# A change to a kernel

A Trainium2 kernel in raw Bass for eight cores. Each change is traced through the code before it is run; then its result is given, and at the end why.

## The inputs

From the reference program:

~~~python
D_MODEL = 1024
BATCH = 4
SEQ = 4096
DEPTH = 1
CTX_LEN = 256
GRID_W = 64
D_ATTN = 512
N_HEADS_A = 8
HEAD_DIM = D_ATTN // N_HEADS_A
D_CONV = D_MODEL - D_ATTN
CONV_WIDTH = 31
NA_ROWS = 8
NA_COLS = 16
Q_BLOCK_COLS = 16
K_BLOCK_COLS = Q_BLOCK_COLS + NA_COLS
D_FF = 2816
FFN_CONV_WIDTH = 3
EPS = 1e-6
ATTN_SCALE = HEAD_DIM ** -0.5
SPLITS = [D_ATTN, 2 * D_ATTN, 3 * D_ATTN, 3 * D_ATTN + D_CONV]
kernel_name = 'hybrid_natten_conformer_dit_layer'
def setup_inputs(seed: int = 0) -> dict:
    key = jax.random.key(seed)
    ks = jax.random.split(key, 20)
    D = D_MODEL
    n_in = 3 * D_ATTN + 2 * D_CONV
    def nrm(k, shape, scale):
        return jax.random.normal(k, shape, jnp.float32) * scale
    return {
        'x': nrm(ks[0], (BATCH, SEQ, D), 1.0),
        'c': nrm(ks[1], (BATCH, D), 1.0),
        'ctx': nrm(ks[2], (BATCH, CTX_LEN, D), 1.0),
        'c_ctx': nrm(ks[3], (D,), 1.0),
        'w_mod': nrm(ks[4], (DEPTH, D, 6 * D), D ** -0.5),
        'b_mod': nrm(ks[5], (DEPTH, 6 * D), 0.02),
        'g_norm1': 1.0 + nrm(ks[6], (DEPTH, D), 0.05),
        'w_in': nrm(ks[7], (DEPTH, D, n_in), D ** -0.5),
        'rpb': nrm(ks[8], (DEPTH, N_HEADS_A, 2 * NA_ROWS - 1, 2 * NA_COLS - 1), 0.5),
        'conv_w': nrm(ks[9], (DEPTH, CONV_WIDTH, D_CONV), CONV_WIDTH ** -0.5),
        'conv_b': nrm(ks[10], (DEPTH, D_CONV), 0.02),
        'ln_g': 1.0 + nrm(ks[11], (DEPTH, D_CONV), 0.05),
        'ln_b': nrm(ks[12], (DEPTH, D_CONV), 0.02),
        'w_out': nrm(ks[13], (DEPTH, D, D), D ** -0.5),
        'g_norm2': 1.0 + nrm(ks[14], (DEPTH, D), 0.05),
        'w_up': nrm(ks[15], (DEPTH, D, 2 * D_FF), D ** -0.5),
        'ffn_conv_w': nrm(ks[16], (DEPTH, FFN_CONV_WIDTH, 2 * D_FF), FFN_CONV_WIDTH ** -0.5),
        'ffn_conv_b': nrm(ks[17], (DEPTH, 2 * D_FF), 0.02),
        'w_down': nrm(ks[18], (DEPTH, D_FF, D), D_FF ** -0.5),
        'g_final': 1.0 + nrm(ks[19], (D,), 0.05),
    }
~~~

## The kernel

This version passes the check below. Parts that the changes do not touch are left out, as marked.

~~~python
import numpy as np
from contextlib import ExitStack
import concourse.bass as bass
import concourse.mybir as mybir
from concourse.bass_utils import run_bass_kernel_spmd
F32 = mybir.dt.float32
BF16 = mybir.dt.bfloat16
AF = mybir.ActivationFunctionType
ALU = mybir.AluOpType
D = 1024
NT = 19
NOWN = 16
NQ = 17
TOK = NT * 128
NQT = NQ * 128
DFF = 2816
NFC = 22
EPS = 1e-6
FF_GROUPS = [4, 4, 4, 4, 3, 3]
GSTART = [sum(FF_GROUPS[:i]) for i in range(6)]
GMAX = 4
FF_BLOCKS = [(0, 410), (410, 410), (820, 410), (1230, 410), (1640, 408)]
NTAB = 13
GROUPS = [(0, 2), (2, 4), (6, 4), (10, 4), (14, 3), (17, 2)]
GATES = (8, 9, 10, 11, 20, 21, 22, 23)
CN = 512
CBLOCKS = [(2048, 16)] + [(b * CN, CN) for b in range(4)]
UB = CN + 28
UW = 15 + NQT + 1
H2W = 2 + NOWN * 128
NFRONT = NT + 2
ETAB = [(h, t0, n) for h in range(8) for (t0, n) in ((0, 7), (7, 6))]
class Engine:
    def __init__(self, e):
        self.e = e
        self.seen = {}
    def wait_ge(self, sem, count):
        if count > self.seen.get(id(sem), 0):
            self.e.wait_ge(sem, count)
            self.seen[id(sem)] = count
class Region:
    def __init__(self, lo, hi):
        self.cur, self.hi = lo, hi
    def take(self, size):
        off = (self.cur + 31) // 32 * 32
        assert off + size <= self.hi, (off, size, self.hi)
        self.cur = off + size
        return off
def front_tiles(g):
    if g == len(GROUPS):
        return [NT, NT + 1]
    return list(range(GROUPS[g][0], GROUPS[g][0] + GROUPS[g][1]))
def group_of(i):
    return next(g for g in range(len(GROUPS) + 1) if i in front_tiles(g))
def nq_of(g):
    t0, n = GROUPS[g]
    return max(0, min(n * 128, (NQ - t0) * 128))
def schedule():
# ... lines 59 to 77 left out
        def tick():
            return later.pop(0) if later else []
        out += tick()
        for ch in range(4):
# ... lines 82 to 107 left out
    for t in range(NOWN):
        out += [("op", t), ("n2a", t + 1)]
        if t == 0:
            out += [("n2b", 0)]
        if t == 1:
            out += [("n2c", 0)]
        if t == 11:
            out += [("dscale", 0)]
        if t >= 1:
            out += [("n2b", t)]
        if t >= 3:
            out += [("n2c", t - 2)]
    out += [("n2b", 16), ("n2c", 14), ("n2c", 15), ("n2c", 16)]
    pend = []
    for gi, n in enumerate(FF_GROUPS):
        done = 0
        for bi, (o0, no) in enumerate(FF_BLOCKS):
            out += [("up", gi, bi, i) for i in range(n)]
            out += pend
            if bi == 0 and gi + 1 < len(FF_GROUPS):
                out += [("load", gi + 1)]
            if bi == 3 and gi + 1 < len(FF_GROUPS):
                out += [("dscale", gi + 1)]
            pend = [("down", gi, t) for t in range(done, (o0 + no) // 128)]
            done = (o0 + no) // 128
    out += pend + [("last",)]
    return out
def pv_steps(m):
    qt, h = m // 8, m % 8
    return [("pv", m)] + ([("ynorm", qt, h // 4)] if h in (3, 7) else []) + ([("yfin", qt - 1)] if h == 2 and qt else [])
def keys_of(qt):
    kts = list(range(max(0, qt - 2), max(qt + 2, 3) + 1))
    return kts, len(kts), 0 if qt == 0 else (4 if qt == 1 else 8)
def blocks_of_tile(t):
    return [bi for bi, (o0, no) in enumerate(FF_BLOCKS) if o0 < (t + 1) * 128 and o0 + no > t * 128]
def build():
    nc = bass.Bass("TRN2", target_bir_lowering=False)
    def din(name, shape):
        return nc.dram_tensor(name, list(shape), F32, kind="ExternalInput").ap()
# ... lines 147 to 168 left out
    out_d = nc.dram_tensor("out", [NOWN * 128, D], F32, kind="ExternalOutput").ap()
# ... lines 170 to 173 left out
    with ExitStack() as top:
        def sem(name):
            return top.enter_context(nc.semaphore(name))
        def sb(region, name, shape, dt):
            size = int(np.prod(shape[1:])) * (2 if dt == BF16 else 4)
            return nc.alloc_sbuf_tensor_at("sb_" + name, list(shape), dt, offset=region.take(size))
        LO, HI = 16512, 229344
        C_END = LO + 10752
        Y_END = C_END + 34816
        K_END = Y_END + 78400
        XM_END = Y_END + 65536
        H2_END = XM_END + 32800
        E_LO = HI - (26624 + 3584 + 64)
        W_LO = HI - (3 * GMAX * 2048 + 96)
# ... lines 188 to 195 left out
        gt2b = sb(r, "gt2b", [128, D], F32)
        fcw = sb(r, "fcw", [128, 44, 3], F32)
# ... lines 198 to 201 left out
        lngT = sb(r, "lngT", [128, 4], F32)
        lnbT = sb(r, "lnbT", [128, 4], F32)
        epsT = sb(r, "epsT", [128, 1], F32)
        r = Region(Y_END, K_END)
        kT = sb(r, "kT", [128, 4, TOK], BF16)
        qT = sb(r, "qT", [128, 4, NQT], BF16)
        vaug = sb(r, "vaug", [128, NT, 8 * 65], BF16)
        U_LO = (r.cur + 31) // 32 * 32
# ... lines 210 to 214 left out
        BST_LO = (r.cur + 31) // 32 * 32
# ... lines 216 to 258 left out
        xm = sb(r, "xm", [128, NOWN, D], F32)
# ... lines 260 to 262 left out
        wupg, wupv, wdn = [None, None], [None, None], [None, None]
        wupg[0] = sb(r, "wupg0", [128, 8, GMAX * 128], BF16)
        wupv[0] = sb(r, "wupv0", [128, 8, GMAX * 128], BF16)
        wdn[0] = sb(r, "wdn0", [128, GMAX, D], BF16)
# ... lines 267 to 274 left out
        wupv[1] = sb(r, "wupv1", [128, 8, GMAX * 128], BF16)
        wdn[1] = sb(r, "wdn1", [128, GMAX, D], BF16)
        gfb = sb(r, "gfb", [128, D], F32)
        ot = [sb(r, f"ot{i}", [128, D], F32) for i in range(3)]
        sq3 = sb(r, "sq3", [128, D], BF16)
        ssq3 = [sb(r, f"ssq3{i}", [128, 1], F32) for i in range(3)]
        rst3 = [sb(r, f"rst3{i}", [128, 1], F32) for i in range(3)]
        r = Region(C_END, Y_END)
        hid = sb(r, "hid", [128, GMAX, NOWN * 128], BF16)
        gl = [sb(r, f"gl{i}", [128, 412], F32) for i in range(2)]
        vl = [sb(r, f"vl{i}", [128, 412], F32) for i in range(2)]
        sl = [sb(r, f"sl{i}", [128, 412], F32) for i in range(2)]
        PSBIG = top.enter_context(nc.psum_tensor("psbig", [128, 8 * 512], F32))
        PS = [PSBIG[:, i * 512:(i + 1) * 512] for i in range(8)]
# ... lines 289 to 295 left out
        d_upg = [sem(f"d_upg{i}") for i in range(2)]
        d_upv = [sem(f"d_upv{i}") for i in range(2)]
        d_dn = [sem(f"d_dn{i}") for i in range(2)]
        d_ot = [sem(f"d_ot{i}") for i in range(3)]
        d_acc = [sem(f"d_acc{i}") for i in range(8)]
        p_mod, p_row, p_tr, p_k, p_q, p_g, p_a, p_v, p_kc, p_vc = [
            sem("p_" + n) for n in ("mod", "row", "tr", "k", "q", "g", "a", "v", "kc", "vc")]
        p_cv, p_s1, p_s2, p_qk, p_pv, p_fin, p_hx, p_op, p_n2, p_ug, p_uv, p_dn = [
            sem("p_" + n) for n in ("cv", "s1", "s2", "qk", "pv", "fin", "hx", "op", "n2", "ug", "uv", "dn")]
        a_c, a_cr, a_ssq, a_std, a_q, a_sg, a_v, a_etab = [
            sem("a_" + n) for n in ("c", "cr", "ssq", "std", "q", "sg", "v", "etab")]
        a_cv, a_sqb, a_rsd, a_yc, a_ex, a_ssq2, a_std2, a_xn2, a_hh = [
            sem("a_" + n) for n in ("cv", "sqb", "rsd", "yc", "ex", "ssq2", "std2", "xn2", "hh")]
        a_gl, a_vl, a_sl, a_ot, a_ssq3, a_std3 = [sem("a_" + n) for n in ("gl", "vl", "sl", "ot", "ssq3", "std3")]
        v_init, v_mod, v_A1, v_A2, v_gt, v_rst, v_xn, v_hm, v_h, v_k, v_u, v_kc, v_vc = [
            sem("v_" + n) for n in ("init", "mod", "A1", "A2", "gt", "rst", "xn", "hm", "h", "k", "u", "kc", "vc")]
        v_w4, v_cvb, v_ln, v_ws, v_qb, v_q0, v_pb, v_rec, v_on, v_yT = [
            sem("v_" + n) for n in ("w4", "cvb", "ln", "ws", "qb", "q0", "pb", "rec", "on", "yT")]
        v_h20, v_xh, v_xm, v_rst2, v_hm2, v_h2, v_ds = [sem("v_" + n) for n in ("h20", "xh", "xm", "rst2", "hm2", "h2", "ds")]
        v_g1, v_gl, v_v1, v_vl, v_ot, v_rst3, v_fin = [sem("v_" + n) for n in ("g1", "gl", "v1", "vl", "ot", "rst3", "fin")]
        g_qb, g_hid = sem("g_qb"), sem("g_hid")
        ORDER = schedule()
        NTH = {}
        TOTAL = {}
        for step in ORDER:
# ... lines 321 to 323 left out
        USES = []
        for step in ORDER:
# ... lines 326 to 329 left out
        EMPTIED = {"k": v_k, "q": a_q, "gate": a_sg, "u": v_u, "v": a_v, "kc": v_kc, "vc": v_vc}
        def proj_bank(use):
            n = USES.index(use)
            if n < 4:
                return PS[1 + n % 4], None, 0
            old = USES[n - 4]
            return PS[1 + n % 4], EMPTIED[old[0]], NTH[old if old[0] != "gate" else ("u",) + old[1:]]
        def h_buf(g):
            return hT[(g + 1) % 2]
        def last_read_h(g):
            return p_v, NTH[("v", GROUPS[g][0] + GROUPS[g][1] - 1)]
        def u4_landed(b):
            return 256 * (b // 2 + 1)
        def qk_banks(n):
            return ((0, 1), (2, 3), (6, 7))[n % 3]
        def down_banks(t):
            return 4 + (2 * t) % 4
        def up_nth(gi, bi):
            return NTH[("up", gi, bi, FF_GROUPS[gi] - 1)]
        TUP = TOTAL["up"]
        N_ACC = 5 * NOWN
        def acc_landed(m):
            return d_acc[m % 8], 16 * (m // 8 + 1)
        def pe():
            q, T = Engine(nc.tensor), nc.tensor
            def project(use, n, lhs, rhs, done):
                ps, emptied, count = proj_bank(use)
                if emptied is not None:
                    q.wait_ge(emptied, count)
                for kc in range(8):
                    mm = T.matmul(ps[:, 0:n], lhs(kc), rhs(kc), start=(kc == 0), stop=(kc == 7))
                mm.then_inc(done, 1)
            for step in ORDER:
                kind = step[0]
# ... lines 364 to 509 left out
                elif kind == "n2c":
# ... lines 511 to 516 left out
                    else:
# ... lines 518 to 521 left out
                        for kc in range(8):
                            mm = T.transpose(tps[:, kc * 128:(kc + 1) * 128], xn2[(i - 1) % 4][:, kc * 128:(kc + 1) * 128], ident[:])
                    mm.then_inc(p_n2, 1)
                elif kind == "up":
                    gi, bi, i = step[1:]
# ... lines 527 to 529 left out
                    if n < 2:
                        q.wait_ge(v_xm, NOWN)
                    q.wait_ge(v_h20, 1)
                    q.wait_ge(v_h2, min((o0 + no) // 128, NOWN - 1) + 1)
                    q.wait_ge(d_upg[s], 16 * (gi // 2 + 1))
                    if o0 + no == NOWN * 128:
                        q.wait_ge(a_hh, 8)
                    q.wait_ge(v_gl, n - 1)
                    for kc in range(8):
                        mm = T.matmul(PS[bg][:, 0:no + 2], wupg[s][:, kc, i * 128:(i + 1) * 128],
                                      h2T[:, kc, o0:o0 + no + 2], start=(kc == 0), stop=(kc == 7))
                    mm.then_inc(p_ug, 1)
                    q.wait_ge(d_upv[s], 16 * (gi // 2 + 1))
                    q.wait_ge(v_vl, n - 1)
                    for kc in range(8):
                        mm = T.matmul(PS[bg + 1][:, 0:no + 2], wupv[s][:, kc, i * 128:(i + 1) * 128],
                                      h2T[:, kc, o0:o0 + no + 2], start=(kc == 0), stop=(kc == 7))
                    mm.then_inc(p_uv, 1)
                elif kind == "down":
# ... lines 549 to 551 left out
                    if m < 2:
                        q.wait_ge(v_hm2, NOWN)
                    q.wait_ge(g_hid, up_nth(gi, blocks_of_tile(t)[-1]))
                    q.wait_ge(v_ds, gi + 1)
                    if m - 2 < N_ACC:
                        q.wait_ge(a_ot, m - 1)
                    else:
                        q.wait_ge(v_ot, m - 1 - N_ACC)
                    for half in range(2):
                        for i in range(n):
                            mm = T.matmul(PS[b0 + half][:, :], hid[:, i, t * 128:(t + 1) * 128],
                                          wdn[s][:, i, half * 512:(half + 1) * 512], start=(i == 0), stop=(i == n - 1))
                    mm.then_inc(p_dn, 1)
        def act():
            q, A = Engine(nc.scalar), nc.scalar
            q.wait_ge(d_c, 160)
            A.activation(ccb[:], cc[:], AF.Silu).then_inc(a_c, 1)
            A.activation(crep[:], cc[:, :, 0:1].broadcast_to([128, 8, 128]), AF.Silu).then_inc(a_cr, 1)
            for step in ORDER:
                kind = step[0]
                if kind == "norm":
                    i = step[1]
                    q.wait_ge(v_init, 2)
                    q.wait_ge(d_xt[i % 2], 16 * (i // 2 + 1))
                    A.activation(sqj[:], xt[i % 2][:], AF.Square, accum_out=ssq[i % 2][:]).then_inc(a_ssq, 1)
                    q.wait_ge(a_ssq, i + 1)
                    q.wait_ge(v_xn, i - 1)
                    A.activation(rst[i % 2][:], ssq[i % 2][:], AF.Sqrt, bias=epsT[:, 0:1], scale=1.0 / D).then_inc(a_std, 1)
                elif kind == "etab" and step[1] >= 1:
                    k = step[1] - 1
# ... lines 582 to 584 left out
                elif kind == "q":
                    g, ch = step[1:]
                    n, c0 = nq_of(g), GROUPS[g][0] * 128
                    q.wait_ge(p_q, NTH[step])
                    A.mul(qT[:, ch, c0:c0 + n], proj_bank(step)[0][:, 0:n], 0.125).then_inc(a_q, 1)
                elif kind == "u":
                    g, ch = step[1:]
                    n = nq_of(g)
                    q.wait_ge(p_g, NTH[step])
                    q.wait_ge(v_u, NTH[step] - 2)
                    A.activation(sg[ch % 2][:, 0:n], proj_bank(("gate", g, ch))[0][:, 0:n], AF.Sigmoid).then_inc(a_sg, 1)
                elif kind == "v":
                    t = step[1]
                    q.wait_ge(v_init, 3)
                    q.wait_ge(p_v, NTH[step])
                    A.copy(vaug[:, t, :].rearrange("p (h e) -> p h e", e=65)[:, :, 0:64],
                           proj_bank(step)[0].rearrange("p (h e) -> p h e", e=64)).then_inc(a_v, 1)
                elif kind == "conv":
# ... lines 603 to 606 left out
                    q.wait_ge(v_cvb, 4 * (b - 1) + c + 1)
                    A.activation(cv[:, c, 0:n], ps[:, 0:n], AF.Identity, bias=cbT[:, c:c + 1]).then_inc(a_cv, 1)
                    q.wait_ge(p_s2, b)
                    A.activation(sqb[:, c, 0:n], ps[:, 0:n], AF.Square, bias=cbT[:, c:c + 1]).then_inc(a_sqb, 1)
                elif kind == "convln":
                    b = step[1]
                    tok0, n = CBLOCKS[b]
                    q.wait_ge(v_ln, 12 * b + 3)
                    A.activation(rsd[:, 0:n], rsd[:, 0:n], AF.Sqrt, bias=epsT[:, 0:1]).then_inc(a_rsd, 1)
                    for c in range(4):
                        q.wait_ge(v_ln, 12 * b + 6 + 2 * c)
# ... lines 618 to 640 left out
                elif kind == "n2b":
# ... lines 642 to 645 left out
                    q.wait_ge(v_rst2, i + 1)
                    A.activation(xn2[k][0:npart, :], src, AF.Copy, scale=rst2[k][0:npart, 0:1]).then_inc(a_xn2, 1)
                elif kind == "n2c" and step[1] == 0:
                    q.wait_ge(p_n2, 1)
                    for kc in range(8):
                        A.activation(h2T[:, kc, H2W - 1:H2W], PS[7][:, kc:kc + 1], AF.Identity,
                                     bias=SH2[:, kc:kc + 1], scale=A2[:, kc:kc + 1]).then_inc(a_hh, 1)
                elif kind == "up":
                    gi, bi, i = step[1:]
# ... lines 655 to 657 left out
                    if n == 0:
                        q.wait_ge(p_op, NOWN)
                    A.activation(gl[k][:, 0:no], PS[2 * k][:, 1:1 + no], AF.Identity, bias=fcb[:, j:j + 1],
                                 scale=fcw[:, j, 1:2]).then_inc(a_gl, 1)
                    q.wait_ge(p_uv, n + 1)
                    q.wait_ge(g_hid, n - 1)
                    A.activation(vl[k][:, 0:no], PS[2 * k + 1][:, 1:1 + no], AF.Identity, bias=fcb[:, NFC + j:NFC + j + 1],
                                 scale=fcw[:, NFC + j, 1:2]).then_inc(a_vl, 1)
                    q.wait_ge(v_gl, n + 1)
                    A.activation(sl[k][:, 0:no], gl[k][:, 0:no], AF.Silu).then_inc(a_sl, 1)
                elif kind == "down":
                    gi, t = step[1:]
                    m = NTH[step] - 1
                    b0 = down_banks(t) * 512
                    if gi + 1 < len(FF_GROUPS):
                        q.wait_ge(p_dn, m + 1)
                        if m == 0:
                            q.wait_ge(p_n2, 17)
                        if m >= 3:
                            q.wait_ge(*acc_landed(m - 3))
                        A.copy(ot[m % 3][:], PSBIG[:, b0:b0 + 1024]).then_inc(a_ot, 1)
                    else:
                        q.wait_ge(v_ot, t + 1)
                        A.activation(sq3[:], ot[t % 3][:], AF.Square, accum_out=ssq3[t % 3][:]).then_inc(a_ssq3, 1)
                        q.wait_ge(a_ssq3, t + 1)
                        q.wait_ge(v_fin, t - 2)
                        A.activation(rst3[t % 3][:], ssq3[t % 3][:], AF.Sqrt, bias=epsT[:, 0:1], scale=1.0 / D).then_inc(a_std3, 1)
        def dve():
            q, V = Engine(nc.vector), nc.vector
            V.memset(ones[:], 1.0).then_inc(v_init, 1)
            V.memset(epsT[:], EPS).then_inc(v_init, 1)
            V.memset(vaug[:], 1.0).then_inc(v_init, 1)
            V.memset(vcaug[:], 1.0).then_inc(v_init, 1)
            V.memset(uT[:, :, 0:15], 0.0).then_inc(v_init, 1)
            def finish(t):
                q.wait_ge(a_std3, t + 1)
                V.reciprocal(rst3[t % 3][:], rst3[t % 3][:]).then_inc(v_rst3, 1)
                q.wait_ge(v_rst3, t + 1)
                q.wait_ge(d_gf, 16)
                V.scalar_tensor_tensor(ot[t % 3][:], ot[t % 3][:], rst3[t % 3][:, 0:1], gfb[:], ALU.mult, ALU.mult).then_inc(v_fin, 1)
            for step in ORDER:
                kind = step[0]
                if kind == "mod" and step[1] in GATES:
# ... lines 701 to 703 left out
                    q.wait_ge(p_row, n + 1)
                    V.tensor_tensor(dst[:, o:o + 256], PS[5][:, 0:256], dst[:, o:o + 256], ALU.add).then_inc(v_gt, 1)
                elif kind == "modA":
                    q.wait_ge(d_c, 160)
                    q.wait_ge(p_mod, 8)
                    V.tensor_tensor(modT[:, 0:16, :], PS[0][:, 0:32].rearrange("p (c t) -> p c t", t=2),
                                    bmT[:, 0:16].unsqueeze(2).broadcast_to([128, 16, 2]), ALU.add).then_inc(v_mod, 1)
                    q.wait_ge(v_mod, 1)
                    V.tensor_copy(SH1[:], modT[:, 0:8, :]).then_inc(v_mod, 1)
                    V.scalar_tensor_tensor(A1[:], modT[:, 8:16, :], 1.0, g1T[:].unsqueeze(2).broadcast_to([128, 8, 2]),
                                           ALU.add, ALU.mult).then_inc(v_A1, 1)
                elif kind == "modB":
                    q.wait_ge(p_mod, 24)
# ... lines 717 to 733 left out
                elif kind == "turn":
# ... lines 735 to 744 left out
                    q.wait_ge(v_hm, i + 1)
                    V.tensor_tensor(hv, hv, SH1[:, :, var:var + 1].broadcast_to([128, 8, 128]), ALU.add).then_inc(v_h, 1)
                elif kind == "k":
                    g, ch = step[1:]
                    n, c0 = GROUPS[g][1] * 128, GROUPS[g][0] * 128
                    q.wait_ge(p_k, NTH[step])
                    V.tensor_copy(kT[:, ch, c0:c0 + n], proj_bank(step)[0][:, 0:n]).then_inc(v_k, 1)
                elif kind == "u":
                    g, ch = step[1:]
                    n, c0 = nq_of(g), GROUPS[g][0] * 128
                    q.wait_ge(p_a, NTH[step])
                    q.wait_ge(a_sg, NTH[step])
                    V.tensor_tensor(uT[:, ch, 15 + c0:15 + c0 + n], proj_bank(step)[0][:, 0:n], sg[ch % 2][:, 0:n],
                                    ALU.mult).then_inc(v_u, 1)
                elif kind == "kc":
                    ch = step[1]
                    q.wait_ge(p_kc, ch + 1)
                    V.tensor_copy(kcT[:, ch, :], proj_bank(step)[0][:, 0:256]).then_inc(v_kc, 1)
                elif kind == "vc":
                    t = step[1]
                    q.wait_ge(v_init, 4)
                    q.wait_ge(p_vc, t + 1)
                    V.tensor_copy(vcaug[:, t, :].rearrange("p (h e) -> p h e", e=65)[:, :, 0:64],
                                  proj_bank(step)[0].rearrange("p (h e) -> p h e", e=64)).then_inc(v_vc, 1)
# ... lines 769 to 774 left out
                elif kind == "convln":
# ... lines 776 to 779 left out
                    q.wait_ge(p_s1, b + 1)
                    V.tensor_scalar(mean[:, 0:n], PS[2][:, 0:n], 1.0 / 512, None, ALU.mult).then_inc(v_ln, 1)
                    q.wait_ge(v_ln, s0 + 1)
                    V.tensor_tensor(rsd[:, 0:n], mean[:, 0:n], mean[:, 0:n], ALU.mult).then_inc(v_ln, 1)
                    q.wait_ge(v_ln, s0 + 2)
                    q.wait_ge(p_s2, b + 1)
# ... lines 786 to 836 left out
                elif kind == "op":
# ... lines 838 to 840 left out
                    q.wait_ge(p_op, t + 1)
                    V.tensor_tensor(xm[:, t, :], PSBIG[:, b0:b0 + 1024], xr[t % 3][:], ALU.add).then_inc(v_xm, 1)
                elif kind == "n2b":
                    i = step[1]
                    rs = rst2[(i + 3) % 4][0:(1 if i == 0 else 128), :]
                    q.wait_ge(a_std2, i + 1)
                    V.reciprocal(rs, rs).then_inc(v_rst2, 1)
                elif kind == "n2c" and step[1] >= 1:
                    i = step[1]
                    hv = h2T[:, :, 1 + (i - 1) * 128:1 + i * 128]
                    q.wait_ge(v_A2, 1)
                    q.wait_ge(p_n2, i + 1)
                    V.tensor_tensor(hv, PS[6 + (i + 1) % 2].bitcast(BF16)[:, 0:1024].rearrange("p (c t) -> p c t", t=128),
                                    A2[:].unsqueeze(2).broadcast_to([128, 8, 128]), ALU.mult).then_inc(v_hm2, 1)
                    q.wait_ge(v_hm2, i)
                    V.tensor_tensor(hv, hv, SH2[:].unsqueeze(2).broadcast_to([128, 8, 128]), ALU.add).then_inc(v_h2, 1)
                elif kind == "dscale":
                    gi = step[1]
                    n, s = FF_GROUPS[gi], gi % 2
                    q.wait_ge(d_dn[s], 16 * (gi // 2 + 1))
                    V.tensor_tensor(wdn[s][:, 0:n, :], wdn[s][:, 0:n, :], gt2b[:].unsqueeze(1).broadcast_to([128, n, D]),
                                    ALU.mult).then_inc(v_ds, 1)
                elif kind == "up":
                    gi, bi, i = step[1:]
                    n, j = NTH[step] - 1, GSTART[gi] + i
                    k, no = n % 2, FF_BLOCKS[bi][1]
                    for acc, ps, ch, first, half, full in ((gl[k], PS[2 * k], j, a_gl, v_g1, v_gl),
                                                           (vl[k], PS[2 * k + 1], NFC + j, a_vl, v_v1, v_vl)):
                        q.wait_ge(first, n + 1)
                        V.scalar_tensor_tensor(acc[:, 0:no], ps[:, 0:no], fcw[:, ch, 0:1], acc[:, 0:no], ALU.mult, ALU.add).then_inc(half, 1)
                        q.wait_ge(half, n + 1)
                        V.scalar_tensor_tensor(acc[:, 0:no], ps[:, 2:2 + no], fcw[:, ch, 2:3], acc[:, 0:no], ALU.mult, ALU.add).then_inc(full, 1)
                elif kind == "down" and step[1] + 1 == len(FF_GROUPS):
                    t = step[2]
                    b0 = down_banks(t) * 512
                    q.wait_ge(p_dn, NTH[step])
                    q.wait_ge(*acc_landed(4 * NOWN + t))
                    if t < 3:
                        q.wait_ge(*acc_landed(N_ACC - 3 + (t - N_ACC % 3) % 3))
                    else:
                        q.wait_ge(d_ot[t % 3], 16 * (t // 3))
                    V.tensor_tensor(ot[t % 3][:], PSBIG[:, b0:b0 + 1024], xm[:, t, :], ALU.add).then_inc(v_ot, 1)
                    if t >= 1:
                        finish(t - 1)
                elif kind == "last":
                    finish(NOWN - 1)
        def pool():
            q, G = Engine(nc.gpsimd), nc.gpsimd
            G.dma_start(out=ident[:], in_=ident_d).then_inc(d_id, 16)
            G.dma_start(out=id4[:], in_=id4_d).then_inc(d_g, 16)
            for b in range(2):
                G.dma_start(out=wm[b][:], in_=wmod_v[:, :, b * 256:(b + 1) * 256]).then_inc(d_wm[b], 16)
            for step in ORDER:
# ... lines 894 to 917 left out
                elif kind == "load":
# ... lines 919 to 923 left out
                    elif gi == 1:
                        q.wait_ge(p_n2, 17)
                        q.wait_ge(p_op, NOWN)
                    else:
                        q.wait_ge(p_uv, NTH[("up", gi - 2, 4, FF_GROUPS[gi - 2] - 1)])
                    G.dma_start(out=wupg[s][:, :, 0:n * 128], in_=wup_v[:, :, j0 * 128:(j0 + n) * 128]).then_inc(d_upg[s], 16)
                    G.dma_start(out=wupv[s][:, :, 0:n * 128], in_=wup_v[:, :, DFF + j0 * 128:DFF + (j0 + n) * 128]).then_inc(d_upv[s], 16)
                    if gi >= 2:
                        q.wait_ge(p_dn, NTH[("down", gi - 2, NOWN - 1)])
                    G.dma_start(out=wdn[s][:, 0:n, :],
                                in_=wdn_d[j0 * 128:(j0 + n) * 128, :].rearrange("(c p) n -> p c n", p=128)).then_inc(d_dn[s], 16)
                elif kind == "up":
                    gi, bi, i = step[1:]
                    n = NTH[step] - 1
                    k, (o0, no) = n % 2, FF_BLOCKS[bi]
                    q.wait_ge(a_sl, n + 1)
                    q.wait_ge(v_vl, n + 1)
                    if gi >= 1:
                        q.wait_ge(p_dn, NTH[("down", gi - 1, min((o0 + no - 1) // 128, NOWN - 1))])
                    else:
                        q.wait_ge(p_op, NOWN)
                    G.tensor_tensor(hid[:, i, o0:o0 + no], sl[k][:, 0:no], vl[k][:, 0:no], ALU.mult).then_inc(g_hid, 1)
                elif kind == "down" and step[1] + 1 < len(FF_GROUPS):
                    gi, t = step[1:]
                    m = NTH[step] - 1
                    landed, count = acc_landed(m)
                    q.wait_ge(a_ot, m + 1)
                    if gi >= 1:
                        q.wait_ge(*acc_landed(m - NOWN))
                    else:
                        q.wait_ge(a_xn2, t + 2)
                    G.dma_start(out=xm[:, t, :], in_=ot[m % 3][:], accum_op=ALU.add).then_inc(landed, 16)
        def sp():
            q, S = Engine(nc.sync), nc.sync
            for dst, src in ((fcw, fcw_d), (fcb, fcb_d), (cwT, cw_d), (cbT, cb_d), (lngT, lng_d), (lnbT, lnb_d),
                             (cc, c_d), (bmT, bmodT_d), (g1T, g1T_d), (g2T, g2T_d)):
                S.dma_start(out=dst[:], in_=src).then_inc(d_c, 16)
            for n, dst in enumerate((gt1b, gt2b)):
                S.dma_start(out=dst[:], in_=bmodG_d[n * D:(n + 1) * D].partition_broadcast(128)).then_inc(d_gt[n], 16)
            for step in ORDER:
                kind = step[0]
                if kind == "norm":
                    i = step[1]
                    src = x_d[i * 128:(i + 1) * 128, :] if i < NT else ctx_d[(i - NT) * 128:(i - NT + 1) * 128, :]
                    q.wait_ge(v_xn, i - 1)
                    S.dma_start(out=xt[i % 2][:], in_=src).then_inc(d_xt[i % 2], 16)
                elif kind == "conv" and step[2] == 0:
                    b = step[1]
                    tok0, n = CBLOCKS[b]
                    if b == 0:
                        q.wait_ge(v_init, 5)
                        q.wait_ge(v_u, TOTAL["u"])
                        q.wait_ge(v_A2, 1)
                        q.wait_ge(p_mod, 24)
                        q.wait_ge(p_vc, 2)
                    q.wait_ge(p_cv, 4 * (b - 1))
                    for j in range(4):
                        for sh in range(4):
                            S.dma_start(out=u4[b % 2][32 * sh:32 * sh + 32, :, j, 0:n + 28],
                                        in_=uT[32 * j:32 * j + 32, :, tok0 + sh:tok0 + sh + n + 28]).then_inc(d_u4[b % 2], 16)
                elif kind == "oh":
                    q.wait_ge(p_fin, NQ)
                    S.dma_start(out=xh[:], in_=x_d[2048:2049, :]).then_inc(d_xh, 16)
                elif kind == "op":
                    t = step[1]
                    q.wait_ge(v_xm, t - 2)
                    S.dma_start(out=xr[t % 3][:], in_=x_d[t * 128:(t + 1) * 128, :]).then_inc(d_xr[t % 3], 16)
                elif kind == "up" and step[1:] == (0, 0, 0):
                    q.wait_ge(p_op, NOWN)
                    q.wait_ge(p_n2, 17)
                    S.dma_start(out=gfb[:], in_=gfin_d.partition_broadcast(128)).then_inc(d_gf, 16)
                elif kind == "down" and step[1] + 1 == len(FF_GROUPS) and step[2] >= 1:
                    t = step[2] - 1
                    q.wait_ge(v_fin, t + 1)
                    S.dma_start(out=out_d[t * 128:(t + 1) * 128, :], in_=ot[t % 3][:]).then_inc(d_ot[t % 3], 16)
                elif kind == "last":
                    t = NOWN - 1
                    q.wait_ge(v_fin, t + 1)
                    S.dma_start(out=out_d[t * 128:(t + 1) * 128, :], in_=ot[t % 3][:]).then_inc(d_ot[t % 3], 16)
            for i in range(3):
                q.wait_ge(d_ot[i], 16 * ((NOWN - 1 - i) // 3 + 1))
        pe()
        act()
        dve()
# ... lines 1008 to 1010 left out
def _bias_tables(rpb, half):
    H = rpb.shape[0]
    ext = np.concatenate([rpb.reshape(H, -1), np.full((H, 1), -30000.0, np.float32)], axis=1)
    MASK = 15 * 31
# ... lines 1015 to 1017 left out
    for ti, (qt, kt) in enumerate(specs):
# ... lines 1019 to 1028 left out
        KR, R = np.meshgrid(krg, rg, indexing="ij")
        KC, C = np.meshgrid(kcg, cg, indexing="ij")
        RS = np.broadcast_to(rs[None, :], KR.shape)
        CS = np.broadcast_to(cs[None, :], KR.shape)
# ... lines 1033 to 1038 left out
def _colT(v, n):
    return np.ascontiguousarray(v.reshape(n, 128).T)
def make_in_maps(x, c, ctx, c_ctx, w_mod, b_mod, g_norm1, w_in, rpb, conv_w, conv_b, ln_g, ln_b,
# ... lines 1042 to 1045 left out
    shared = {
# ... lines 1047 to 1054 left out
        "ident4": np.ascontiguousarray(np.tile(np.eye(32, dtype=f), (4, 1))),
    }
    for core in range(8):
        b, half = core // 2, core % 2
# ... lines 1059 to 1072 left out
_NC_CACHE = {}
# ... lines 1074 to 1080 left out
    for core in range(8):
        b, half = core // 2, core % 2
# ... lines 1083 to 1089 left out
~~~

## The check

Each version is built for the chip and then run in the instruction-level simulator with its race detector on. The run must end, and the outputs must be finite and agree with the reference within bounds. A version can fail by a data race, a semaphore race, a deadlock, NaN or inf, wrong values, a read of memory that it has not written, or a refusal by the build. The simulator fills memory that was never written with NaN and refuses most reads of bytes that still belong to an earlier tile.

## Change 1, to the kernel above

~~~diff
--- before.py
+++ after.py
@@ -16,7 +16,7 @@
 DFF = 2816
 NFC = 22
 EPS = 1e-6
-FF_GROUPS = [4, 4, 4, 4, 3, 3]
+FF_GROUPS = [3, 3, 4, 4, 4, 4]
 GSTART = [sum(FF_GROUPS[:i]) for i in range(6)]
 GMAX = 4
 FF_BLOCKS = [(0, 410), (410, 410), (820, 410), (1230, 410), (1640, 408)]
@@ -111,8 +111,8 @@
             out += [("n2b", 0)]
         if t == 1:
             out += [("n2c", 0)]
-        if t == 11:
-            out += [("dscale", 0)]
+        if 9 <= t < 9 + FF_GROUPS[0]:
+            out += [("dscale", 0, t - 9)]
         if t >= 1:
             out += [("n2b", t)]
         if t >= 3:
@@ -120,14 +120,18 @@
     out += [("n2b", 16), ("n2c", 14), ("n2c", 15), ("n2c", 16)]
     pend = []
     for gi, n in enumerate(FF_GROUPS):
-        done = 0
+        done, more = 0, gi + 1 < len(FF_GROUPS)
+        scale = [("dscale", gi + 1, i) for i in range(FF_GROUPS[gi + 1])] if more else []
         for bi, (o0, no) in enumerate(FF_BLOCKS):
-            out += [("up", gi, bi, i) for i in range(n)]
+            for i in range(n):
+                out += [("up", gi, bi, i)]
+                if i >= 1:
+                    out += [pend.pop(0)] if pend else []
+                if bi >= 3 and scale:
+                    out += [scale.pop(0)]
             out += pend
-            if bi == 0 and gi + 1 < len(FF_GROUPS):
+            if bi == 0 and more:
                 out += [("load", gi + 1)]
-            if bi == 3 and gi + 1 < len(FF_GROUPS):
-                out += [("dscale", gi + 1)]
             pend = [("down", gi, t) for t in range(done, (o0 + no) // 128)]
             done = (o0 + no) // 128
     out += pend + [("last",)]
@@ -202,6 +206,7 @@
         lngT = sb(r, "lngT", [128, 4], F32)
         lnbT = sb(r, "lnbT", [128, 4], F32)
         epsT = sb(r, "epsT", [128, 1], F32)
+        mhalf = sb(r, "mhalf", [128, 1], F32)
         r = Region(Y_END, K_END)
         kT = sb(r, "kT", [128, 4, TOK], BF16)
         qT = sb(r, "qT", [128, 4, NQT], BF16)
@@ -275,7 +280,7 @@
         wupv[1] = sb(r, "wupv1", [128, 8, GMAX * 128], BF16)
         wdn[1] = sb(r, "wdn1", [128, GMAX, D], BF16)
         gfb = sb(r, "gfb", [128, D], F32)
-        ot = [sb(r, f"ot{i}", [128, D], F32) for i in range(3)]
+        v2 = [sb(r, f"v2{i}", [128, 412], F32) for i in range(2)]
         sq3 = sb(r, "sq3", [128, D], BF16)
         ssq3 = [sb(r, f"ssq3{i}", [128, 1], F32) for i in range(3)]
         rst3 = [sb(r, f"rst3{i}", [128, 1], F32) for i in range(3)]
@@ -296,8 +301,7 @@
         d_upg = [sem(f"d_upg{i}") for i in range(2)]
         d_upv = [sem(f"d_upv{i}") for i in range(2)]
         d_dn = [sem(f"d_dn{i}") for i in range(2)]
-        d_ot = [sem(f"d_ot{i}") for i in range(3)]
-        d_acc = [sem(f"d_acc{i}") for i in range(8)]
+        d_out = sem("d_out")
         p_mod, p_row, p_tr, p_k, p_q, p_g, p_a, p_v, p_kc, p_vc = [
             sem("p_" + n) for n in ("mod", "row", "tr", "k", "q", "g", "a", "v", "kc", "vc")]
         p_cv, p_s1, p_s2, p_qk, p_pv, p_fin, p_hx, p_op, p_n2, p_ug, p_uv, p_dn = [
@@ -306,14 +310,14 @@
             sem("a_" + n) for n in ("c", "cr", "ssq", "std", "q", "sg", "v", "etab")]
         a_cv, a_sqb, a_rsd, a_yc, a_ex, a_ssq2, a_std2, a_xn2, a_hh = [
             sem("a_" + n) for n in ("cv", "sqb", "rsd", "yc", "ex", "ssq2", "std2", "xn2", "hh")]
-        a_gl, a_vl, a_sl, a_ot, a_ssq3, a_std3 = [sem("a_" + n) for n in ("gl", "vl", "sl", "ot", "ssq3", "std3")]
+        a_gl, a_vl, a_v2, a_sl, a_ssq3 = [sem("a_" + n) for n in ("gl", "vl", "v2", "sl", "ssq3")]
         v_init, v_mod, v_A1, v_A2, v_gt, v_rst, v_xn, v_hm, v_h, v_k, v_u, v_kc, v_vc = [
             sem("v_" + n) for n in ("init", "mod", "A1", "A2", "gt", "rst", "xn", "hm", "h", "k", "u", "kc", "vc")]
         v_w4, v_cvb, v_ln, v_ws, v_qb, v_q0, v_pb, v_rec, v_on, v_yT = [
             sem("v_" + n) for n in ("w4", "cvb", "ln", "ws", "qb", "q0", "pb", "rec", "on", "yT")]
         v_h20, v_xh, v_xm, v_rst2, v_hm2, v_h2, v_ds = [sem("v_" + n) for n in ("h20", "xh", "xm", "rst2", "hm2", "h2", "ds")]
-        v_g1, v_gl, v_v1, v_vl, v_ot, v_rst3, v_fin = [sem("v_" + n) for n in ("g1", "gl", "v1", "vl", "ot", "rst3", "fin")]
-        g_qb, g_hid = sem("g_qb"), sem("g_hid")
+        v_g1, v_gl, v_vl, v_dn, v_fin = [sem("v_" + n) for n in ("g1", "gl", "vl", "dn", "fin")]
+        g_qb, g_va, g_hid, g_ms3, g_rst3 = [sem("g_" + n) for n in ("qb", "va", "hid", "ms3", "rst3")]
         ORDER = schedule()
         NTH = {}
         TOTAL = {}
@@ -347,9 +351,7 @@
         def up_nth(gi, bi):
             return NTH[("up", gi, bi, FF_GROUPS[gi] - 1)]
         TUP = TOTAL["up"]
-        N_ACC = 5 * NOWN
-        def acc_landed(m):
-            return d_acc[m % 8], 16 * (m // 8 + 1)
+        N_PART = (len(FF_GROUPS) - 1) * NOWN
         def pe():
             q, T = Engine(nc.tensor), nc.tensor
             def project(use, n, lhs, rhs, done):
@@ -541,6 +543,7 @@
                     mm.then_inc(p_ug, 1)
                     q.wait_ge(d_upv[s], 16 * (gi // 2 + 1))
                     q.wait_ge(v_vl, n - 1)
+                    q.wait_ge(a_v2, n - 1)
                     for kc in range(8):
                         mm = T.matmul(PS[bg + 1][:, 0:no + 2], wupv[s][:, kc, i * 128:(i + 1) * 128],
                                       h2T[:, kc, o0:o0 + no + 2], start=(kc == 0), stop=(kc == 7))
@@ -552,11 +555,8 @@
                     if m < 2:
                         q.wait_ge(v_hm2, NOWN)
                     q.wait_ge(g_hid, up_nth(gi, blocks_of_tile(t)[-1]))
-                    q.wait_ge(v_ds, gi + 1)
-                    if m - 2 < N_ACC:
-                        q.wait_ge(a_ot, m - 1)
-                    else:
-                        q.wait_ge(v_ot, m - 1 - N_ACC)
+                    q.wait_ge(v_ds, GSTART[gi] + n)
+                    q.wait_ge(v_dn, m - 1)
                     for half in range(2):
                         for i in range(n):
                             mm = T.matmul(PS[b0 + half][:, :], hid[:, i, t * 128:(t + 1) * 128],
@@ -595,7 +595,7 @@
                     A.activation(sg[ch % 2][:, 0:n], proj_bank(("gate", g, ch))[0][:, 0:n], AF.Sigmoid).then_inc(a_sg, 1)
                 elif kind == "v":
                     t = step[1]
-                    q.wait_ge(v_init, 3)
+                    q.wait_ge(v_init, 4)
                     q.wait_ge(p_v, NTH[step])
                     A.copy(vaug[:, t, :].rearrange("p (h e) -> p h e", e=65)[:, :, 0:64],
                            proj_bank(step)[0].rearrange("p (h e) -> p h e", e=64)).then_inc(a_v, 1)
@@ -663,38 +663,26 @@
                     q.wait_ge(g_hid, n - 1)
                     A.activation(vl[k][:, 0:no], PS[2 * k + 1][:, 1:1 + no], AF.Identity, bias=fcb[:, NFC + j:NFC + j + 1],
                                  scale=fcw[:, NFC + j, 1:2]).then_inc(a_vl, 1)
+                    A.mul(v2[k][:, 0:no], PS[2 * k + 1][:, 2:2 + no], fcw[:, NFC + j, 2:3]).then_inc(a_v2, 1)
                     q.wait_ge(v_gl, n + 1)
                     A.activation(sl[k][:, 0:no], gl[k][:, 0:no], AF.Silu).then_inc(a_sl, 1)
-                elif kind == "down":
-                    gi, t = step[1:]
-                    m = NTH[step] - 1
-                    b0 = down_banks(t) * 512
-                    if gi + 1 < len(FF_GROUPS):
-                        q.wait_ge(p_dn, m + 1)
-                        if m == 0:
-                            q.wait_ge(p_n2, 17)
-                        if m >= 3:
-                            q.wait_ge(*acc_landed(m - 3))
-                        A.copy(ot[m % 3][:], PSBIG[:, b0:b0 + 1024]).then_inc(a_ot, 1)
-                    else:
-                        q.wait_ge(v_ot, t + 1)
-                        A.activation(sq3[:], ot[t % 3][:], AF.Square, accum_out=ssq3[t % 3][:]).then_inc(a_ssq3, 1)
-                        q.wait_ge(a_ssq3, t + 1)
-                        q.wait_ge(v_fin, t - 2)
-                        A.activation(rst3[t % 3][:], ssq3[t % 3][:], AF.Sqrt, bias=epsT[:, 0:1], scale=1.0 / D).then_inc(a_std3, 1)
+                elif kind == "down" and step[1] + 1 == len(FF_GROUPS):
+                    t = step[2]
+                    q.wait_ge(v_dn, N_PART + t + 1)
+                    q.wait_ge(a_ssq3, t)
+                    A.activation(sq3[:], xm[:, t, :], AF.Square, accum_out=ssq3[t % 3][:]).then_inc(a_ssq3, 1)
         def dve():
             q, V = Engine(nc.vector), nc.vector
             V.memset(ones[:], 1.0).then_inc(v_init, 1)
             V.memset(epsT[:], EPS).then_inc(v_init, 1)
+            V.memset(mhalf[:], -0.5).then_inc(v_init, 1)
             V.memset(vaug[:], 1.0).then_inc(v_init, 1)
             V.memset(vcaug[:], 1.0).then_inc(v_init, 1)
             V.memset(uT[:, :, 0:15], 0.0).then_inc(v_init, 1)
             def finish(t):
-                q.wait_ge(a_std3, t + 1)
-                V.reciprocal(rst3[t % 3][:], rst3[t % 3][:]).then_inc(v_rst3, 1)
-                q.wait_ge(v_rst3, t + 1)
+                q.wait_ge(g_rst3, t + 1)
                 q.wait_ge(d_gf, 16)
-                V.scalar_tensor_tensor(ot[t % 3][:], ot[t % 3][:], rst3[t % 3][:, 0:1], gfb[:], ALU.mult, ALU.mult).then_inc(v_fin, 1)
+                V.scalar_tensor_tensor(xm[:, t, :], xm[:, t, :], rst3[t % 3][:, 0:1], gfb[:], ALU.mult, ALU.mult).then_inc(v_fin, 1)
             for step in ORDER:
                 kind = step[0]
                 if kind == "mod" and step[1] in GATES:
@@ -762,7 +750,7 @@
                     V.tensor_copy(kcT[:, ch, :], proj_bank(step)[0][:, 0:256]).then_inc(v_kc, 1)
                 elif kind == "vc":
                     t = step[1]
-                    q.wait_ge(v_init, 4)
+                    q.wait_ge(v_init, 5)
                     q.wait_ge(p_vc, t + 1)
                     V.tensor_copy(vcaug[:, t, :].rearrange("p (h e) -> p h e", e=65)[:, :, 0:64],
                                   proj_bank(step)[0].rearrange("p (h e) -> p h e", e=64)).then_inc(v_vc, 1)
@@ -855,37 +843,41 @@
                     q.wait_ge(v_hm2, i)
                     V.tensor_tensor(hv, hv, SH2[:].unsqueeze(2).broadcast_to([128, 8, 128]), ALU.add).then_inc(v_h2, 1)
                 elif kind == "dscale":
-                    gi = step[1]
-                    n, s = FF_GROUPS[gi], gi % 2
+                    gi, i = step[1:]
+                    s = gi % 2
                     q.wait_ge(d_dn[s], 16 * (gi // 2 + 1))
-                    V.tensor_tensor(wdn[s][:, 0:n, :], wdn[s][:, 0:n, :], gt2b[:].unsqueeze(1).broadcast_to([128, n, D]),
-                                    ALU.mult).then_inc(v_ds, 1)
+                    V.tensor_tensor(wdn[s][:, i, :], wdn[s][:, i, :], gt2b[:], ALU.mult).then_inc(v_ds, 1)
                 elif kind == "up":
                     gi, bi, i = step[1:]
                     n, j = NTH[step] - 1, GSTART[gi] + i
                     k, no = n % 2, FF_BLOCKS[bi][1]
-                    for acc, ps, ch, first, half, full in ((gl[k], PS[2 * k], j, a_gl, v_g1, v_gl),
-                                                           (vl[k], PS[2 * k + 1], NFC + j, a_vl, v_v1, v_vl)):
-                        q.wait_ge(first, n + 1)
-                        V.scalar_tensor_tensor(acc[:, 0:no], ps[:, 0:no], fcw[:, ch, 0:1], acc[:, 0:no], ALU.mult, ALU.add).then_inc(half, 1)
-                        q.wait_ge(half, n + 1)
-                        V.scalar_tensor_tensor(acc[:, 0:no], ps[:, 2:2 + no], fcw[:, ch, 2:3], acc[:, 0:no], ALU.mult, ALU.add).then_inc(full, 1)
-                elif kind == "down" and step[1] + 1 == len(FF_GROUPS):
-                    t = step[2]
+                    q.wait_ge(a_gl, n + 1)
+                    V.scalar_tensor_tensor(gl[k][:, 0:no], PS[2 * k][:, 0:no], fcw[:, j, 0:1], gl[k][:, 0:no],
+                                           ALU.mult, ALU.add).then_inc(v_g1, 1)
+                    q.wait_ge(v_g1, n + 1)
+                    V.scalar_tensor_tensor(gl[k][:, 0:no], PS[2 * k][:, 2:2 + no], fcw[:, j, 2:3], gl[k][:, 0:no],
+                                           ALU.mult, ALU.add).then_inc(v_gl, 1)
+                    q.wait_ge(a_v2, n + 1)
+                    V.scalar_tensor_tensor(vl[k][:, 0:no], PS[2 * k + 1][:, 0:no], fcw[:, NFC + j, 0:1], vl[k][:, 0:no],
+                                           ALU.mult, ALU.add).then_inc(v_vl, 1)
+                elif kind == "down":
+                    gi, t = step[1:]
                     b0 = down_banks(t) * 512
                     q.wait_ge(p_dn, NTH[step])
-                    q.wait_ge(*acc_landed(4 * NOWN + t))
-                    if t < 3:
-                        q.wait_ge(*acc_landed(N_ACC - 3 + (t - N_ACC % 3) % 3))
-                    else:
-                        q.wait_ge(d_ot[t % 3], 16 * (t // 3))
-                    V.tensor_tensor(ot[t % 3][:], PSBIG[:, b0:b0 + 1024], xm[:, t, :], ALU.add).then_inc(v_ot, 1)
-                    if t >= 1:
-                        finish(t - 1)
+                    V.tensor_tensor(xm[:, t, :], PSBIG[:, b0:b0 + 1024], xm[:, t, :], ALU.add).then_inc(v_dn, 1)
+                    if gi + 1 == len(FF_GROUPS) and t >= 2:
+                        finish(t - 2)
                 elif kind == "last":
+                    finish(NOWN - 2)
                     finish(NOWN - 1)
         def pool():
             q, G = Engine(nc.gpsimd), nc.gpsimd
+            def rstd3(t):
+                q.wait_ge(a_ssq3, t + 1)
+                q.wait_ge(v_fin, t - 2)
+                G.tensor_scalar(rst3[t % 3][:], ssq3[t % 3][:], 1.0 / D, EPS, ALU.mult, ALU.add).then_inc(g_ms3, 1)
+                q.wait_ge(g_ms3, t + 1)
+                G.tensor_tensor(rst3[t % 3][:], rst3[t % 3][:], mhalf[:], ALU.pow).then_inc(g_rst3, 1)
             G.dma_start(out=ident[:], in_=ident_d).then_inc(d_id, 16)
             G.dma_start(out=id4[:], in_=id4_d).then_inc(d_g, 16)
             for b in range(2):
@@ -936,25 +928,27 @@
                     gi, bi, i = step[1:]
                     n = NTH[step] - 1
                     k, (o0, no) = n % 2, FF_BLOCKS[bi]
+                    q.wait_ge(v_vl, n + 1)
+                    q.wait_ge(a_v2, n + 1)
+                    G.tensor_tensor(vl[k][:, 0:no], vl[k][:, 0:no], v2[k][:, 0:no], ALU.add).then_inc(g_va, 1)
+                    q.wait_ge(g_va, n + 1)
                     q.wait_ge(a_sl, n + 1)
-                    q.wait_ge(v_vl, n + 1)
                     if gi >= 1:
                         q.wait_ge(p_dn, NTH[("down", gi - 1, min((o0 + no - 1) // 128, NOWN - 1))])
                     else:
                         q.wait_ge(p_op, NOWN)
                     G.tensor_tensor(hid[:, i, o0:o0 + no], sl[k][:, 0:no], vl[k][:, 0:no], ALU.mult).then_inc(g_hid, 1)
-                elif kind == "down" and step[1] + 1 < len(FF_GROUPS):
-                    gi, t = step[1:]
-                    m = NTH[step] - 1
-                    landed, count = acc_landed(m)
-                    q.wait_ge(a_ot, m + 1)
-                    if gi >= 1:
-                        q.wait_ge(*acc_landed(m - NOWN))
-                    else:
-                        q.wait_ge(a_xn2, t + 2)
-                    G.dma_start(out=xm[:, t, :], in_=ot[m % 3][:], accum_op=ALU.add).then_inc(landed, 16)
+                elif kind == "down" and step[1] + 1 == len(FF_GROUPS):
+                    t = step[2]
+                    if t >= 1:
+                        rstd3(t - 1)
+                elif kind == "last":
+                    rstd3(NOWN - 1)
         def sp():
             q, S = Engine(nc.sync), nc.sync
+            def store(t):
+                q.wait_ge(v_fin, t + 1)
+                S.dma_start(out=out_d[t * 128:(t + 1) * 128, :], in_=xm[:, t, :]).then_inc(d_out, 16)
             for dst, src in ((fcw, fcw_d), (fcb, fcb_d), (cwT, cw_d), (cbT, cb_d), (lngT, lng_d), (lnbT, lnb_d),
                              (cc, c_d), (bmT, bmodT_d), (g1T, g1T_d), (g2T, g2T_d)):
                 S.dma_start(out=dst[:], in_=src).then_inc(d_c, 16)
@@ -971,7 +965,7 @@
                     b = step[1]
                     tok0, n = CBLOCKS[b]
                     if b == 0:
-                        q.wait_ge(v_init, 5)
+                        q.wait_ge(v_init, 6)
                         q.wait_ge(v_u, TOTAL["u"])
                         q.wait_ge(v_A2, 1)
                         q.wait_ge(p_mod, 24)
@@ -992,16 +986,12 @@
                     q.wait_ge(p_op, NOWN)
                     q.wait_ge(p_n2, 17)
                     S.dma_start(out=gfb[:], in_=gfin_d.partition_broadcast(128)).then_inc(d_gf, 16)
-                elif kind == "down" and step[1] + 1 == len(FF_GROUPS) and step[2] >= 1:
-                    t = step[2] - 1
-                    q.wait_ge(v_fin, t + 1)
-                    S.dma_start(out=out_d[t * 128:(t + 1) * 128, :], in_=ot[t % 3][:]).then_inc(d_ot[t % 3], 16)
+                elif kind == "down" and step[1] + 1 == len(FF_GROUPS) and step[2] >= 2:
+                    store(step[2] - 2)
                 elif kind == "last":
-                    t = NOWN - 1
-                    q.wait_ge(v_fin, t + 1)
-                    S.dma_start(out=out_d[t * 128:(t + 1) * 128, :], in_=ot[t % 3][:]).then_inc(d_ot[t % 3], 16)
-            for i in range(3):
-                q.wait_ge(d_ot[i], 16 * ((NOWN - 1 - i) // 3 + 1))
+                    store(NOWN - 2)
+                    store(NOWN - 1)
+            q.wait_ge(d_out, 16 * NOWN)
         pe()
         act()
         dve()
~~~

### Trace

1. The hunks, in order.
 - `FF_GROUPS` becomes `[3, 3, 4, 4, 4, 4]`, so `GSTART` is 0, 3, 6, 10, 14, 18.
 - `dscale` steps become one per chunk, at t = 9..11 for group 0.
 - The FFN loop interleaves `up`, `down` and `dscale`.
 - New `mhalf`; the `ot` tiles give way to `v2[0..1]`.
 - Semaphores: `d_ot`, `d_acc`, `a_ot`, `a_std3`, `v_ot`, `v_v1` and `v_rst3` go; `d_out`, `a_v2`, `v_dn`, `g_va`, `g_ms3` and `g_rst3` come.
 - PE waits on `a_v2`, a new `v_ds` count and `v_dn`.
 - ACT computes `v2`; the PSUM copy to `ot` is gone.
 - `v_init` waits rise by one.
 - DVE adds PSUM into `xm` for every group; `finish` works in `xm`.
 - Pool does the `vl`+`v2` add and the rstd; the accumulating DMA is gone.
 - SP stores from `xm`.

2. Schedule. Block ends are 410, 820, 1230, 1640 and 2048, so the `down` ranges are t 0..2, 3..5, 6..8, 9..11 and 12..15. Group 0: block 0 has no pend. Block 1 emits up 0, up 1, down 0, up 2, down 1, then down 2. Between groups, downs 12..15 of gi-1 fall in block 0 of gi and all precede `load(gi+1)`. `scale` has 2n slots in blocks 3 and 4: at least 6, against at most 4 chunks. Every chunk is emitted.

3. `v_ds`. PE waits `GSTART[gi] + n`: 3, 6, 10, 14, 18, 22. DVE increments once per chunk in the same order. Group 0 has t = 9, 10, 11, giving 3. `load(0)` is not in the printed op loop, so it stands earlier, in left-out lines; its gi == 0 waits are also left out. The rest of the `dscale` path is visible and agrees.

4. Can a queue wait on a later step? PE `up` n waits `v_gl`, `v_vl`, `a_v2` ≥ n-1: two uses back. PE `down` waits `g_hid` for the tile's last block, all emitted before. Pool `up` in block 4 of gi waits `p_dn` of (gi-1, 15), issued in block 0 of gi. Pool `load(gi+1)` waits `p_dn` of (gi-1, 15), just before it in order. DVE `down` (5, t) runs `finish(t-2)`, needing `g_rst3` ≥ t-1, which Pool makes at step down t-1. That needs `a_ssq3` ≥ t-1, from ACT at step down t-2, which needs the DVE add of t-2. At `last`, `rstd3(15)` needs `v_fin` ≥ 13, from `finish(12)` at down 14. Every dependency points back, so no cycle appears.

5. Up banks. ACT reads `PS[2k+1]` for `vl` then `v2`; DVE reads it after `a_v2` ≥ n+1. Does that also cover the `vl` write, now that `a_vl` is not waited? Both are ACT instructions with `vl` first; the Trainium skill's TensorE page calls ACT strict FIFO, and the counted `v_init` waits of this code lean on the same kind of order. Meanwhile DVE works on bank 2k for `gl`, a different bank. PE rewrites 2k+1 only after both `v_vl` and `a_v2` of use n-2.

6. Buffers of the up path. `v2[k]` is rewritten by ACT after `g_hid` ≥ n-1; Pool's last read of it (the add) precedes that product, and Pool waits `g_va` between. `vl[k]` and `sl[k]` close by the same wait. Pool's add waits `v_vl` and `a_v2`, both n+1. Arithmetic: centre tap plus bias, plus tap 0 on DVE, plus tap 2 in `v2`. All three taps are present.

7. `v2` occupies the bytes where `ot` stood. The former first writer waited `p_n2` ≥ 17 on ACT; that wait left with the block. Could the first `v2[0]` write hit `xn2` or `xr` still being read? The layout there is partly left out, so assume it can. ACT has waited `p_op` ≥ 16 and `p_uv` ≥ 1. That PE matmul follows every `n2c` transpose on the queue; the TensorE page states matmuls complete in program order, and a transpose is one. The code rests on that already: `load` frees `wupg` on `p_uv` alone. `xr` readers are covered because PE waits `v_xm` ≥ 16 before up 0. Ordered, whatever aliases there.

8. Down banks 4..7. t even uses 4 and 5, odd 6 and 7; 16 is even, so m keeps parity across groups. PE waits `v_dn` ≥ m-1, meaning down m-2 was read. For m = 0 and 1 it waits `v_hm2` ≥ 16, with `v_xm` already waited. m = 80 follows v_dn ≥ 79. No collision found.

9. `xm` in place. The group 0 add overwrites `xm[:, t]`, which ACT read for the second norm. The old `a_xn2` wait is gone. PE's m < 2 wait on `v_hm2` ≥ 16 follows `p_n2` ≥ 17, whose transposes consume all `xn2`, so the reads ended before `p_dn` ≥ 1. Group gi's add reads what gi-1's DVE add wrote, 16 steps before: DVE waits `p_dn` ≥ m+1, PE had `v_dn` ≥ m-1, which covers m-16. One PSUM input per instruction, as the VectorE rule asks.

10. Final norm. ACT waits `v_dn` ≥ 80+t+1, then squares `xm[:, t, :]`. Can it overwrite `ssq3[t % 3]` before Pool read t-3? For t = 3: DVE at down 2 ran `finish(0)`, which waited `g_rst3` ≥ 1, before its add for t = 3. So `v_dn` ≥ 84 implies `rstd3(0)` is done. The last trip, t = 15, follows `finish(12)` likewise. `rst3` reuse waits `v_fin` ≥ t-2. `finish` rewrites `xm` only after `g_rst3` ≥ t+1, hence after the square. The value is (ssq/D + EPS)^-0.5.

11. `mhalf` is the third memset. ACT's first `v` waits `v_init` ≥ 4, and `a_ssq3` then carries that order to Pool. `vaug`, `vcaug` and `uT` move to counts 4, 5 and 6, and the three printed waits follow; `ones` and `epsT` keep 1 and 2. `mhalf` adds at most 32 aligned bytes to the constant region, whose total cannot be formed from the printed lines. The later region shrinks: 12288 bytes of `ot` against about 3328 of `v2`.

12. Operand legality. `A.mul` takes a `[128,1]` fp32 scale; an ACTIVATE accepts a per-partition scale, so the hardware can do it, and whether this builder call takes it is not shown. Pool's `tensor_scalar` and `tensor_tensor` touch SBUF only. On `ALU.pow` for GpSimd the Trainium skill does not say; this is an open point, not a fault.

13. Stores. All 16 DMAs raise `d_out`; the only wait is 256, the full total, so no partial count can satisfy it. `store(t)` waits `v_fin` ≥ t+1, and `xm[:, t]` is not written again. `gfb` is waited by `d_gf` ≥ 16. SP's order is 0..13, then 14 and 15 at `last`.

14. Weighing. No ordering or value fault was found. The riskiest new access is the first `v2[0]` write over bytes of the earlier phase; `q.wait_ge(p_uv, n + 1)` closes it through PE's program order. Remaining doubt sits with a build refusal (`pow` on Pool, the AP in `A.mul`, the constant region's size). The forecast is a pass.

Verdict before the run: it passes the check (chance of passing: 80 in 100).

### Result

The version passed the check. It also gave the right result on a Trainium2 chip.

## Why change 1 passed

A near version failed with a data race:

~~~text
PsumBankConflict: PSUM bank conflict (core 0): DVE READ(psbig) and the earlier Activation READ(psbig) both use PSUM bank 1, partitions 0-31, and nothing orders them: the earlier instruction is Activation instruction #382 and engine DVE is only synchronized with Activation instructions through #381.
Prior Instruction I-9192 : ACT Activation out=[dt.float32@sb_v20_136_set:[[412, 128], [1, 410]]] in=[dt.float32@psbig_set+514:[[4096, 128], [1, 410]], 0, dt.float32@sb_fcw_51_set+68:[[132, 128], [1, 1]], 0] func=ActivationFunctionType.Identity  update:S[a_v2]++1
[cut]
~~~

From that version to this one:

~~~diff
--- before.py
+++ after.py
@@ -670,4 +670,5 @@
                     t = step[2]
                     q.wait_ge(v_dn, N_PART + t + 1)
+                    q.wait_ge(a_ssq3, t)
                     A.activation(sq3[:], xm[:, t, :], AF.Square, accum_out=ssq3[t % 3][:]).then_inc(a_ssq3, 1)
         def dve():
@@ -857,5 +858,5 @@
                     V.scalar_tensor_tensor(gl[k][:, 0:no], PS[2 * k][:, 2:2 + no], fcw[:, j, 2:3], gl[k][:, 0:no],
                                            ALU.mult, ALU.add).then_inc(v_gl, 1)
-                    q.wait_ge(a_vl, n + 1)
+                    q.wait_ge(a_v2, n + 1)
                     V.scalar_tensor_tensor(vl[k][:, 0:no], PS[2 * k + 1][:, 0:no], fcw[:, NFC + j, 0:1], vl[k][:, 0:no],
                                            ALU.mult, ALU.add).then_inc(v_vl, 1)
~~~

The likeliest break was the value path's third tap, which the change moves from DVE to ACT. ACT now reads bank 2k+1 twice for each `up`, once for `vl[k]` and once for `v2[k]`, and DVE then reads the same bank from column 0. The Trainium skill's PSUM page decides it: two engines on one bank and quadrant collide, reads against reads included, whatever the columns. DVE therefore has to wait for the second ACT read. This version does so with `q.wait_ge(a_v2, n + 1)`, and `v2` follows `vl` on ACT's FIFO queue.

The near version waited for `a_vl`, which counts only the first read. Its message fits: the ACT instruction #382 writes `sb_v20`, reads psbig from offset 514 (bank 1, column 2) and updates `a_v2`, while DVE is synchronized only through #381, likely the `vl` activation. The DVE reader is not printed; likely it is the `vl` `scalar_tensor_tensor`.

The two `gl` operations, which DVE issues before this wait, use bank 2k. PE rewrites bank 2k+1 only after both `v_vl` and `a_v2` reach n-1. The near version's effect on a chip was not run.

The trace in hindsight. Step 5 decided it: "DVE reads it after `a_v2` ≥ n+1" is exactly the line the near version lacked, though the step went on to ask about the `vl` write and step 14 ranked the `v2` aliasing first. Step 10 passes over `q.wait_ge(a_ssq3, t)`, which orders the successive ACT squares into the single `sq3`; the near version lacked it too, but the printed part of its message does not concern it. Steps 3 and 7 rested partly on left-out lines. The pass settles step 12's doubts about `ALU.pow` on Pool and the scale in `A.mul`, step 11's space doubt, and the aliasing in step 7 as far as this layout goes; the chip run agrees.

To carry over. When a change adds a second read of a PSUM bank on one engine, check that another engine's access to that bank and quadrant waits for the last of those reads, even if all are reads of different columns.
